# Output projection (w_out) re-chunked into k-halves of 512 columns, with each PSUM accumulation split over two units

A Trainium2 kernel in Tile, reviewed for correctness before it was run.

## The reference

~~~python
import math
import jax, jax.numpy as jnp
from jax import lax
import numpy as np
D_MODEL = 1024
BATCH = 1
SEQ = 512
DEPTH = 1
HEAD_DIM = 64
FOX_HEADS = 8
FOX_WIDTH = FOX_HEADS * HEAD_DIM
DIFF_HEADS = 4
DIFF_QK_WIDTH = DIFF_HEADS * 2 * HEAD_DIM
DIFF_V_DIM = 2 * HEAD_DIM
DIFF_V_WIDTH = DIFF_HEADS * DIFF_V_DIM
IN_WIDTH = 3 * FOX_WIDTH + FOX_HEADS + 2 * DIFF_QK_WIDTH + DIFF_V_WIDTH + 2 * D_MODEL
MEM_LEN = 256
CROSS_HEADS = 4
CROSS_WIDTH = CROSS_HEADS * HEAD_DIM
N_GROUPS = 4
EXPERTS_PER_GROUP = 8
N_EXPERTS = N_GROUPS * EXPERTS_PER_GROUP
TOP_K = 2
D_FF_EXPERT = 512
MOE_BLOCK = 256
Q_BLOCK = 128
ROPE_THETA = 10000.0
NORM_EPS = 1e-6
SUBLN_EPS = 1e-5
FGATE_BIAS_INIT = 3.0
kernel_name = 'hybrid_fox_diffattn_hmoe_block'
def _rms_norm(t, g, eps=NORM_EPS):
    tf = t.astype(jnp.float32)
    tf = tf * lax.rsqrt(jnp.mean(tf * tf, axis=-1, keepdims=True) + eps)
    return (tf * g.astype(jnp.float32)).astype(t.dtype)
def _split_heads(t, n):
    b, s, w = t.shape
    return t.reshape(b, s, n, w // n).transpose(0, 2, 1, 3)
def _merge_heads(t):
    b, h, s, d = t.shape
    return t.transpose(0, 2, 1, 3).reshape(b, s, h * d)
def _in_offsets():
    sizes = (FOX_WIDTH, FOX_WIDTH, FOX_WIDTH, FOX_HEADS, DIFF_QK_WIDTH, DIFF_QK_WIDTH,
             DIFF_V_WIDTH, D_MODEL, D_MODEL)
    return [int(o) for o in np.cumsum(sizes)[:-1]]
def _rope_tables(positions, dtype):
    half = HEAD_DIM // 2
    inv_freq = ROPE_THETA ** (-jnp.arange(half, dtype=jnp.float32) * 2.0 / HEAD_DIM)
    ang = positions.astype(jnp.float32)[..., None] * inv_freq
    cos = jnp.cos(ang)[:, :, None, None, :].astype(dtype)
    sin = jnp.sin(ang)[:, :, None, None, :].astype(dtype)
    return cos, sin
def _rope(t, cos, sin):
    half = t.shape[-1] // 2
    t1, t2 = t[..., :half], t[..., half:]
    return jnp.concatenate([t1 * cos - t2 * sin, t2 * cos + t1 * sin], axis=-1)
def _causal_mask(q0, q1):
    qpos = q0 + jnp.arange(q1 - q0)
    kpos = jnp.arange(q1)
    return qpos[:, None] >= kpos[None, :]
def _fox_attention(q, k, v, log_f):
    c = jnp.cumsum(log_f, axis=-1)
    scale = HEAD_DIM ** -0.5
    n_q = q.shape[2]
    outs = []
    for blk in range(n_q // Q_BLOCK):
        q0, q1 = blk * Q_BLOCK, (blk + 1) * Q_BLOCK
        s = jnp.einsum('bhqd,bhkd->bhqk', q[:, :, q0:q1], k[:, :, :q1]).astype(jnp.float32) * scale
        s = s + c[:, :, q0:q1, None] - c[:, :, None, :q1]
        s = jnp.where(_causal_mask(q0, q1), s, -jnp.inf)
        p = jax.nn.softmax(s, axis=-1).astype(v.dtype)
        outs.append(jnp.einsum('bhqk,bhkd->bhqd', p, v[:, :, :q1]))
    return jnp.concatenate(outs, axis=2)
def _diff_attention(q1, q2, k1, k2, v, lam):
    scale = HEAD_DIM ** -0.5
    n_q = q1.shape[2]
    outs = []
    for blk in range(n_q // Q_BLOCK):
        q0, qe = blk * Q_BLOCK, (blk + 1) * Q_BLOCK
        mask = _causal_mask(q0, qe)
        s1 = jnp.einsum('bhqd,bhkd->bhqk', q1[:, :, q0:qe], k1[:, :, :qe]).astype(jnp.float32) * scale
        s2 = jnp.einsum('bhqd,bhkd->bhqk', q2[:, :, q0:qe], k2[:, :, :qe]).astype(jnp.float32) * scale
        p1 = jax.nn.softmax(jnp.where(mask, s1, -jnp.inf), axis=-1)
        p2 = jax.nn.softmax(jnp.where(mask, s2, -jnp.inf), axis=-1)
        a = (p1 - lam * p2).astype(v.dtype)
        outs.append(jnp.einsum('bhqk,bhkd->bhqd', a, v[:, :, :qe]))
    return jnp.concatenate(outs, axis=2)
def _cross_attention(hx, hm, w_q, w_kv, w_o):
    b, m = hm.shape[0], hm.shape[1]
    q = _split_heads(hx @ w_q, CROSS_HEADS)
    kv = (hm @ w_kv).reshape(b, m, 2, CROSS_HEADS, HEAD_DIM)
    k = kv[:, :, 0].transpose(0, 2, 1, 3)
    v = kv[:, :, 1].transpose(0, 2, 1, 3)
    s = jnp.einsum('bhsd,bhmd->bhsm', q, k).astype(jnp.float32) * HEAD_DIM ** -0.5
    p = jax.nn.softmax(s, axis=-1).astype(v.dtype)
    return _merge_heads(jnp.einsum('bhsm,bhmd->bhsd', p, v)) @ w_o
def _routed_experts(t, expert_ids, gate_w, w_gate, w_up, w_down):
    n_tok, d = t.shape
    n_assign = n_tok * TOP_K
    flat_e = expert_ids.reshape(n_assign).astype(jnp.int32)
    flat_tok = jnp.arange(n_assign, dtype=jnp.int32) // TOP_K
    flat_w = gate_w.reshape(n_assign)
    order = jnp.argsort(flat_e)
    e_sorted = flat_e[order]
    counts = jnp.zeros((N_EXPERTS,), jnp.int32).at[flat_e].add(1)
    padded = (counts + MOE_BLOCK - 1) // MOE_BLOCK * MOE_BLOCK
    pad_end = jnp.cumsum(padded)
    pad_start = pad_end - padded
    seg_start = jnp.cumsum(counts) - counts
    dest = pad_start[e_sorted] + jnp.arange(n_assign, dtype=jnp.int32) - seg_start[e_sorted]
    n_blocks = -(-n_assign // MOE_BLOCK) + N_EXPERTS
    n_rows = n_blocks * MOE_BLOCK
    row_tok = jnp.full((n_rows,), n_tok, jnp.int32).at[dest].set(flat_tok[order])
    row_w = jnp.zeros((n_rows,), t.dtype).at[dest].set(flat_w[order])
    block_start = jnp.arange(n_blocks, dtype=jnp.int32) * MOE_BLOCK
    block_expert = jnp.minimum(jnp.searchsorted(pad_end, block_start, side='right'), N_EXPERTS - 1)
    t_pad = jnp.concatenate([t, jnp.zeros((1, d), t.dtype)], axis=0)
    xs = t_pad[row_tok].reshape(n_blocks, MOE_BLOCK, d)
    def expert_block(args):
        xb, e = args
        hb = jax.nn.silu(xb @ w_gate[e]) * (xb @ w_up[e])
        return hb @ w_down[e]
    ys = lax.map(expert_block, (xs, block_expert)).reshape(n_rows, d)
    out = jnp.zeros((n_tok + 1, d), t.dtype).at[row_tok].add(ys * row_w[:, None])
    return out[:n_tok]
def _hier_moe(t, w_group, b_group, w_expert, b_expert, w_gate, w_up, w_down):
    n_tok = t.shape[0]
    group_logits = (t @ w_group + b_group).astype(jnp.float32)
    group_prob = jax.nn.softmax(group_logits, axis=-1)
    g_sel = jnp.argmax(group_logits, axis=-1)
    g_w = jnp.take_along_axis(group_prob, g_sel[:, None], axis=-1)
    exp_logits = (t @ w_expert + b_expert).astype(jnp.float32).reshape(n_tok, N_GROUPS, EXPERTS_PER_GROUP)
    sel_logits = jnp.take_along_axis(exp_logits, g_sel[:, None, None], axis=1)[:, 0]
    top_vals, top_idx = lax.top_k(sel_logits, TOP_K)
    weights = jax.nn.softmax(top_vals, axis=-1) * g_w
    expert_ids = g_sel[:, None].astype(jnp.int32) * EXPERTS_PER_GROUP + top_idx.astype(jnp.int32)
    return _routed_experts(t, expert_ids, weights.astype(t.dtype), w_gate, w_up, w_down)
def setup_inputs(seed: int = 0) -> dict:
    key = jax.random.key(seed)
    ks = jax.random.split(key, 32)
    f32 = jnp.float32
    L = DEPTH
    def nrm(k, shape, fan_in):
        return jax.random.normal(k, shape, f32) * fan_in ** -0.5
    def gain(k, shape):
        return 1.0 + 0.02 * jax.random.normal(k, shape, f32)
    return {
        'x': jax.random.normal(ks[0], (BATCH, SEQ, D_MODEL), f32),
        'mem': jax.random.normal(ks[1], (BATCH, MEM_LEN, D_MODEL), f32),
        'positions': jnp.broadcast_to(jnp.arange(SEQ, dtype=jnp.int32), (BATCH, SEQ)),
        'g_mix': gain(ks[2], (L, D_MODEL)),
        'w_in': nrm(ks[3], (L, D_MODEL, IN_WIDTH), D_MODEL),
        'b_fgate': FGATE_BIAS_INIT + 0.1 * jax.random.normal(ks[4], (L, FOX_HEADS), f32),
        'w_branch_a': nrm(ks[5], (L, FOX_WIDTH, D_MODEL), FOX_WIDTH),
        'w_branch_b': nrm(ks[6], (L, DIFF_V_WIDTH, D_MODEL), DIFF_V_WIDTH),
        'w_out': nrm(ks[7], (L, D_MODEL, D_MODEL), D_MODEL),
        'lambda_q1': 0.1 * jax.random.normal(ks[8], (L, HEAD_DIM), f32),
        'lambda_k1': 0.1 * jax.random.normal(ks[9], (L, HEAD_DIM), f32),
        'lambda_q2': 0.1 * jax.random.normal(ks[10], (L, HEAD_DIM), f32),
        'lambda_k2': 0.1 * jax.random.normal(ks[11], (L, HEAD_DIM), f32),
        'g_diff_sub': gain(ks[12], (L, DIFF_V_DIM)),
        'g_cross': gain(ks[13], (L, D_MODEL)),
        'g_mem': gain(ks[14], (L, D_MODEL)),
        'w_cq': nrm(ks[15], (L, D_MODEL, CROSS_WIDTH), D_MODEL),
        'w_ckv': nrm(ks[16], (L, D_MODEL, 2 * CROSS_WIDTH), D_MODEL),
        'w_co': nrm(ks[17], (L, CROSS_WIDTH, D_MODEL), CROSS_WIDTH),
        'g_ffn': gain(ks[18], (L, D_MODEL)),
        'w_group': nrm(ks[19], (L, D_MODEL, N_GROUPS), D_MODEL),
        'b_group': 0.01 * jax.random.normal(ks[20], (L, N_GROUPS), f32),
        'w_expert': nrm(ks[21], (L, D_MODEL, N_EXPERTS), D_MODEL),
        'b_expert': 0.01 * jax.random.normal(ks[22], (L, N_EXPERTS), f32),
        'w_exp_gate': nrm(ks[23], (L, N_EXPERTS, D_MODEL, D_FF_EXPERT), D_MODEL),
        'w_exp_up': nrm(ks[24], (L, N_EXPERTS, D_MODEL, D_FF_EXPERT), D_MODEL),
        'w_exp_down': nrm(ks[25], (L, N_EXPERTS, D_FF_EXPERT, D_MODEL), D_FF_EXPERT),
        'g_final': gain(ks[26], (D_MODEL,)),
    }
def reference(x, mem, positions, g_mix, w_in, b_fgate, w_branch_a, w_branch_b, w_out,
              lambda_q1, lambda_k1, lambda_q2, lambda_k2, g_diff_sub, g_cross, g_mem,
              w_cq, w_ckv, w_co, g_ffn, w_group, b_group, w_expert, b_expert,
              w_exp_gate, w_exp_up, w_exp_down, g_final):
    b, s, d = x.shape
    cos, sin = _rope_tables(positions, x.dtype)
    offsets = _in_offsets()
    for l in range(DEPTH):
        lambda_init = 0.8 - 0.6 * math.exp(-0.3 * l)
        h = _rms_norm(x, g_mix[l])
        fq, fk, fv, f_logit, dq, dk, dv, gate_a, gate_b = jnp.split(h @ w_in[l], offsets, axis=-1)
        log_f = jax.nn.log_sigmoid((f_logit + b_fgate[l]).astype(jnp.float32)).transpose(0, 2, 1)
        y_a = _fox_attention(_split_heads(fq, FOX_HEADS), _split_heads(fk, FOX_HEADS),
                             _split_heads(fv, FOX_HEADS), log_f)
        y_a = _merge_heads(y_a)
        dq = _rope(dq.reshape(b, s, DIFF_HEADS, 2, HEAD_DIM), cos, sin)
        dk = _rope(dk.reshape(b, s, DIFF_HEADS, 2, HEAD_DIM), cos, sin)
        lam = (jnp.exp(jnp.sum(lambda_q1[l].astype(jnp.float32) * lambda_k1[l].astype(jnp.float32)))
               - jnp.exp(jnp.sum(lambda_q2[l].astype(jnp.float32) * lambda_k2[l].astype(jnp.float32)))
               + lambda_init)
        y_b = _diff_attention(dq[:, :, :, 0].transpose(0, 2, 1, 3), dq[:, :, :, 1].transpose(0, 2, 1, 3),
                              dk[:, :, :, 0].transpose(0, 2, 1, 3), dk[:, :, :, 1].transpose(0, 2, 1, 3),
                              _split_heads(dv, DIFF_HEADS), lam)
        y_b = _merge_heads(_rms_norm(y_b, g_diff_sub[l], SUBLN_EPS) * (1.0 - lambda_init))
        merged = (jax.nn.sigmoid(gate_a) * (y_a @ w_branch_a[l])
                  + jax.nn.sigmoid(gate_b) * (y_b @ w_branch_b[l]))
        x = x + merged @ w_out[l]
        x = x + _cross_attention(_rms_norm(x, g_cross[l]), _rms_norm(mem, g_mem[l]),
                                 w_cq[l], w_ckv[l], w_co[l])
        hm = _rms_norm(x, g_ffn[l]).reshape(b * s, d)
        x = x + _hier_moe(hm, w_group[l], b_group[l], w_expert[l], b_expert[l],
                          w_exp_gate[l], w_exp_up[l], w_exp_down[l]).reshape(b, s, d)
    return _rms_norm(x, g_final)
_drawn_inputs = setup_inputs
def setup_inputs(seed=0):
    import zlib
    import numpy as np
    out = dict(_drawn_inputs(seed))
    spreads = {}
    factors = {'lambda_k1': 8.0,
     'lambda_q2': 8.0,
     'g_diff_sub': 2.8,
     'g_cross': 8.0,
     'g_mem': 5.702,
     'b_group': 24.784,
     'b_expert': 50.448,
     'g_final': 7.822,
     'g_ffn': 8.0}
    for name, (base, spread) in spreads.items():
        noise = np.random.default_rng([zlib.crc32(name.encode()), seed]).standard_normal(out[name].shape)
        drawn = base * np.exp(spread * noise) if base else spread * noise
        out[name] = __import__('jax').numpy.asarray(drawn.astype(out[name].dtype))
    for name, factor in factors.items():
        out[name] = (out[name] * factor).astype(out[name].dtype)
    return out
~~~

## The kernel before

This version passed the check below.

Parts that the change does not touch are left out, as marked.

~~~python
import math
from contextlib import ExitStack
from fractions import Fraction
import concourse.bass as bass
import concourse.tile as tile
from concourse import mybir
from concourse.bass import ds
from concourse._compat import with_exitstack
F32 = mybir.dt.float32
F32R = mybir.dt.float32r
BF = mybir.dt.bfloat16
I32 = mybir.dt.int32
AF = mybir.ActivationFunctionType
OP = mybir.AluOpType
AX = mybir.AxisListType
P = 128
D = 1024
S = 512
NT = S // P
KD = D // P
MEM = 256
NE = 32
CAP = 64
QUAD = 4
NEG = -1.0e30
NPG = 18
NLD = 3
NPG2 = 4
RING = 15
EARLY = {10: "Z", 11: "Y"}
FF = 512
# ... lines 32 to 40 left out
):
    nc = tc.nc
    V, A, PE, G = nc.vector, nc.scalar, nc.tensor, nc.gpsimd
    cp = ctx.enter_context(tc.tile_pool(name="cp", bufs=1))
    pgp = ctx.enter_context(tc.tile_pool(name="pgp", bufs=NPG))
    ps = ctx.enter_context(tc.tile_pool(name="ps", bufs=1, space=bass.MemoryType.PSUM))
    ctx.enter_context(tc.manual_schedule())
    wstack, cstack = ExitStack(), ExitStack()
    c2 = cstack.enter_context(tc.tile_pool(name="c2", bufs=1, side="right"))
    c1 = wstack.enter_context(tc.tile_pool(name="c1", bufs=1))
    wk = wstack.enter_context(tc.tile_pool(name="wk", bufs=2))
    def page(shape, dt, name):
        return pgp.tile(list(shape), dt, name=name, tag="pg")
    bufs = {"w": 7, "pt": 5, "xn": 3, "tiny": 32, "ld": NLD}
    def work(shape, dt, name, tag="w"):
        return wk.tile(list(shape), dt, name=name, tag=tag, bufs=bufs[tag])
# ... lines 57 to 62 left out
    def bank(name, tag):
        return ps.tile([P, 512], F32, name=name, tag=tag, bufs={"a": 2, "s": 4, "y": 2}[tag])
# ... lines 65 to 68 left out
    X = [page([P, 2, D], F32, f"x{i}") for i in range(2)]
    def xt(t):
        return X[t // 2][:, t % 2]
    def gvec(src, name, tag="xn"):
# ... lines 73 to 76 left out
    for j in range(2):
        nc.sync.dma_start(xt(0)[:, 512 * j:512 * j + 512], xv[:, 0, 512 * j:512 * j + 512])
    gb = gvec(g_mix, "gb_mix")
    class Stream:
        def __init__(self):
            self.spec, self.raw, self.hl = [], {}, {}
            self.loaded = self.done = self.next = 0
            self.lazy = False
# ... lines 85 to 89 left out
        def load(self, upto):
            while self.loaded < min(upto, 2 * len(self.spec), self.done + self.ahead.get(self.loaded // 2, NLD)):
                i, j = divmod(self.loaded, 2)
                src, k, n = self.spec[i]
                sl = slice(j * k // 2, (j + 1) * k // 2)
# ... lines 95 to 105 left out
        def split(self, upto):
            while self.done < min(upto, 2 * len(self.spec)):
                i, j = divmod(self.done, 2)
                self.load(self.done + 1)
                _, k, n = self.spec[i]
                if j == 0:
                    self.hl[i] = [self.new.get((i, u), page)([P, k, n], F32R, f"w{u}{i}") for u in "hl"]
                hi, lo = self.hl[i]
                sl = slice(j * k // 2, (j + 1) * k // 2)
                split(hi[:, sl], lo[:, sl], self.raw[self.done], G if self.done in self.pool else V)
                self.done += 1
                self.load(self.done + 4)
        def use(self, i, j=0):
            self.split(2 * i + 1 + j)
            self.next = 2 * i + 3 + j
            if not self.lazy:
                self.more()
            return self.hl[i]
        def more(self):
            self.split(self.next)
    def split(hi, lo, src, E=V):
        A.activation(hi, src, AF.Copy)
        E.tensor_tensor(lo, src, hi.bitcast(F32), op=OP.subtract)
    W = Stream()
# ... lines 130 to 145 left out
    W.load(1)
    nc.sync.dma_start(xt(1), xv[:, 1])
    W.load(2)
    for t in range(2, NT):
        nc.sync.dma_start(xt(t), xv[:, t])
    jp = c1.tile([P, P], F32, name="jp")
    G.iota(jp, pattern=[[1, P]], base=0, channel_multiplier=-1, allow_small_or_imprecise_dtypes=True)
    identf = cp.tile([P, P], F32, name="identf")
    V.tensor_scalar(identf, jp, 0.0, None, op0=OP.is_equal)
    epsd = cp.tile([P, 1], F32, name="epsd")
    G.memset(epsd, 1e-6)
    onesf = c1.tile([P, P], F32, name="onesf")
    G.memset(onesf, 1.0)
    onesb = c2.tile([P, P], BF, name="onesb")
    G.memset(onesb, 1.0)
    lg_r = c1.tile([P, KD, 8], F32, name="lg_r")
    def small(src, shape, apl, name, dt=F32):
        t = c1.tile(shape, dt, name=name)
# ... lines 164 to 168 left out
    lamv = c1.tile([P, 4, 64], F32, name="lamv")
# ... lines 170 to 173 left out
    gcc = c1.tile([P, KD], F32, name="gcc")
    nc.gpsimd.dma_start(gcc, g_cross[0].rearrange("(k p) -> p k", p=P))
    gfc = cp.tile([P, KD], F32, name="gfc")
    nc.gpsimd.dma_start(gfc, g_ffn[0].rearrange("(k p) -> p k", p=P))
    gfn = cp.tile([P, KD], F32, name="gfn")
    nc.gpsimd.dma_start(gfn, g_final.rearrange("(k p) -> p k", p=P))
    wr = c2.tile([P, KD, 36], F32, name="wr")
    nc.gpsimd.dma_start(wr[:, :, 0:4], w_group[0].rearrange("(k p) n -> p k n", p=P))
    nc.gpsimd.dma_start(wr[:, :, 4:36], w_expert[0].rearrange("(k p) n -> p k n", p=P))
    br = c2.tile([P, 36], F32, name="br")
# ... lines 184 to 240 left out
    def t4(dst, src, n=4):
        for j in range(n):
            PE.transpose(dst[:, j * P:(j + 1) * P], src[:, j * P:(j + 1) * P], identf)
    def mm3(o, lh, ll, rh, rl, first, last):
        PE.matmul(o, lh, rh, start=first, stop=False)
        PE.matmul(o, lh, rl, start=False, stop=False)
        PE.matmul(o, ll, rh, start=False, stop=last)
    def gemm(o, nk, lh, ll, rh, rl, mid=None):
        for k in range(nk):
            if mid is not None and 2 * k == nk:
                mid()
            mm3(o, lh(k), ll(k), rh(k), rl(k), k == 0, k == nk - 1)
    HH = [page([P, 4, S], F32R, f"hh{q}") for q in range(2)]
    HL = [page([P, 4, S], F32R, f"hl{q}") for q in range(2)]
# ... lines 255 to 257 left out
    def nat_unit(chunk, t, dst, d0, name, nt=1, mid=None):
        wh, wl = W.use(chunk, t // 2)
        o = bank(f"{name}p{t}", "a")
        for i in range(nt):
            sl = slice((t + i) * P, (t + i + 1) * P)
            gemm(o[:, 256 * i:256 * i + 256], KD, lambda k: hk(HH, k, sl), lambda k: hk(HL, k, sl),
                 lambda k: wh[:, k, :], lambda k: wl[:, k, :], mid)
        return lambda: A.activation(dst[:, t:t + nt, d0:d0 + 256],
                                    o[:, 0:256 * nt].rearrange("p (t d) -> p t d", d=256), AF.Copy)
    def t_unit(chunk, j, evac, name):
        wh, wl = W.use(chunk, j)
        o = bank(f"{name}p{j}", "a")
        sl = slice(j * P, (j + 1) * P)
        gemm(o, KD, lambda k: wh[:, k, sl], lambda k: wl[:, k, sl], lambda k: hk(HH, k), lambda k: hk(HL, k))
        return lambda: evac(j, o)
    xn = [rms(xt(0), gb, "nx0", 2)]
    def h_trans(t):
        pts = []
# ... lines 276 to 284 left out
    def h_next(t):
        pts = h_trans(t)
        r = rms_stat(xt(t + 1), f"nx{t + 1}") if t + 1 < NT else None
        h_split(t, pts)
        if r is not None:
            xn.append(rms(xt(t + 1), gb, f"nx{t + 1}", r=r))
    warm = bank("warm", "a")
    for i in range(14):
# ... lines 293 to 295 left out
    h_split(0, pts)
    xn.append(rms(xt(1), gb, "nx1"))
    W.split(2)
    W.lazy = True
# ... lines 300 to 307 left out
    lg = c1.tile([P, KD, 16], F32R, name="lg")
# ... lines 309 to 317 left out
    def fox_unit(c, w, j):
        if c not in fqk:
            fqk[c] = [page([P, 2, 2, S], F32R, f"fqk{c}{u}") for u in "hl"]
        h, l = (t[:, w, j] for t in fqk[c])
        sc = 0.125 if w == 0 else 1.0
# ... lines 323 to 344 left out
    trif = c1.tile([P, P], F32, name="trif")
    V.tensor_scalar(trif, jp, 0.0, None, op0=OP.is_ge)
    identb = c1.tile([P, P], BF, name="identb")
    V.tensor_scalar(identb, jp, 0.0, None, op0=OP.is_equal)
    maskb = c1.tile([P, P], BF, name="maskb")
    V.tensor_scalar(maskb, jp, 0.0, NEG, op0=OP.is_gt, op1=OP.mult)
    ltb = c2.tile([P, P], BF, name="ltb")
    V.tensor_scalar(ltb, jp, 0.0, None, op0=OP.is_ge)
    cT = big("cT", (64, S), F32R)
    jm = c1.tile([64, 8], F32, name="jm")
    G.iota(jm, pattern=[[-1, 8]], base=0, channel_multiplier=1, allow_small_or_imprecise_dtypes=True)
    jm2 = c1.tile([64, 8], F32, name="jm2")
    V.tensor_scalar(jm2, jm, 0.0, -1.0, op0=OP.is_equal, op1=OP.mult)
    V.tensor_scalar(jm, jm, 32.0, -1.0, op0=OP.is_equal, op1=OP.mult)
    sel8 = c1.tile([64, 8], F32R, name="sel8")
# ... lines 360 to 367 left out
    cq = c1.tile([P, NT, 8], F32, name="cq")
# ... lines 369 to 384 left out
    def rotary_angles():
# ... lines 386 to 393 left out
        MAGIC = 1.5 * 2.0 ** 23
# ... lines 395 to 398 left out
        G.tensor_scalar(k, k, -MAGIC, None, op0=OP.add)
        kh, kp = scratch(1), scratch(2)
        G.tensor_scalar(kh, k, 1024 * MAGIC, None, op0=OP.add)
        G.tensor_scalar(kh, kh, -1024 * MAGIC, None, op0=OP.add)
        G.tensor_tensor(k, k, kh, op=OP.subtract)
        rest = turn
        for i in range(4):
            p = cut(float(rest), 11 if i < 3 else 24)
            rest -= Fraction(p)
            for part in (kh, k):
                G.tensor_scalar(kp, part, p, None, op0=OP.mult)
                G.tensor_tensor(ang, ang, kp, op=OP.subtract)
# ... lines 411 to 442 left out
    lam = c1.tile([P, 1], F32, name="lam")
    gs8 = c1.tile([P, 1], F32, name="gs8")
# ... lines 445 to 455 left out
    YAH = page([P, 4, S], F32R, "yah")
    YAL = page([P, 4, S], F32R, "yal")
# ... lines 458 to 528 left out
    swp = c1.tile([P, P], F32R, name="swp")
# ... lines 530 to 534 left out
    def rope_unit(g, w, j):
        if g not in dqk:
            dqk[g] = [page([P, 2, 2, S], F32R, f"dqk{g}{u}") for u in "hl"]
        h, l = (t[:, w, j] for t in dqk[g])
        nm = f"r{g}{w}{j}"
# ... lines 540 to 553 left out
    YB = {}
# ... lines 555 to 639 left out
    M = {}
# ... lines 641 to 665 left out
    def kv_unit(i, j):
        if "k" not in M:
            M["k"] = page([P, 4, MEM], F32R, "kch")
            M["v"] = c2.tile([P, 2, MEM], F32, name="cv")
        wh, wl = W.use(c_kv[i], j)
        o = bank(f"kv{i}{j}", "a")[:, 0:256]
        sl = slice(j * P, (j + 1) * P)
        if i == 0:
            gemm(o, KD, lambda k: wh[:, k, sl], lambda k: wl[:, k, sl], lambda k: M["h"][:, k, :],
                 lambda k: M["l"][:, k, :])
        else:
            gemm(o, KD, lambda k: M["h"][:, k, sl], lambda k: M["l"][:, k, sl], lambda k: wh[:, k, :],
                 lambda k: wl[:, k, :])
        if i == 0:
            return lambda: split(M["k"][:, j], M["k"][:, 2 + j], o)
# ... lines 681 to 694 left out
    GT = {}
    def gate_unit(br_, c, j):
        key = (br_, c // 2)
        if key not in GT:
            GT[key] = page([P, 4, S], F32, f"g{br_}{c // 2}")
        d = GT[key][:, 2 * (c % 2) + j]
        return t_unit((c_ga, c_gb)[br_][c], j, lambda j, o: A.activation(d, o, AF.Tanh, scale=0.5), f"w{br_}{c}")
    MH, ML = {}, {}
    def branch_unit(br_, c, j):
        wh, wl = W.use((c_wa, c_wb)[br_][c], j // 2)
        YH, YL = (YAH, YAL) if br_ == 0 else (YB["h"], YB["l"])
        o = bank(f"br{br_}{c}{j}", "a")
        sl = slice(j * P, (j + 1) * P)
        gemm(o, 4, lambda k: wh[:, k, sl], lambda k: wl[:, k, sl], lambda k: YH[:, k, :], lambda k: YL[:, k, :])
        def evac():
            ga = GT[br_, c][:, j]
            V.scalar_tensor_tensor(ga, ga, 1.0, o, op0=OP.add, op1=OP.mult)
            if br_ == 0:
                return
            if not MH:
                for i in range(2):
                    MH[i] = page([P, KD, S // 2], F32R, f"mh{i}")
                    ML[i] = page([P, KD, S // 2], F32R, f"ml{i}")
            V.tensor_tensor(ga, ga, GT[0, c][:, j], op=OP.add)
            for i in range(2):
                sl = slice(i * S // 2, (i + 1) * S // 2)
                A.activation(MH[i][:, 4 * c + j], ga[:, sl], AF.Copy, scale=0.5)
                V.scalar_tensor_tensor(ML[i][:, 4 * c + j], ga[:, sl], 0.5, MH[i][:, 4 * c + j].bitcast(F32),
                                       op0=OP.mult, op1=OP.subtract)
        return evac
    units = []
    dv = None
    def u_fv1():
        for t in range(0, NT, 2):
            units.append(lambda t=t: nat_unit(c_fv[1], t, fv, 256, "fv1", 2))
    def u_dv(c):
        for t in range(0, NT, 2):
            units.append(lambda t=t: nat_unit(c_dv[c], t, dv, 256 * c, f"dv{c}", 2))
    u_fv1()
    for w in range(2):
        for j in range(2):
            units.append(lambda w=w, j=j: fox_unit(1, w, j))
    for w in range(2):
        for j in range(2):
            units.append(lambda w=w, j=j: rope_unit(0, w, j))
    u_dv(0)
    for w in range(2):
        for j in range(2):
            units.append(lambda w=w, j=j: rope_unit(1, w, j))
    u_dv(1)
    for br_ in range(2):
        for c in range(4):
            for j in range(2):
                if (br_, c) == (1, 3):
                    units.append(lambda j=j: mem_trans(j))
                units.append(lambda br_=br_, c=c, j=j: gate_unit(br_, c, j))
            if (br_, c) == (0, 3):
                units.append(lambda: mem_load())
            if (br_, c) == (1, 0):
                units.append(lambda: mem_stat())
            if (br_, c) in ((1, 1), (1, 2)):
                units.append(lambda c=c: mem_norm(c - 1))
            if (br_, c) == (1, 3):
                for i in range(2):
                    for j in range(2):
                        units.append(lambda i=i, j=j: kv_unit(i, j))
            if c % 2 == 1:
                for j in range(4):
                    units.append(lambda br_=br_, c=c, j=j: branch_unit(br_, c // 2, j))
    wov = w_out[0].rearrange("(k p) n -> p k n", p=P)
    c_wo = [W.add(wov[:, :, 256 * c:256 * c + 256], KD, 256) for c in range(4)]
    c_cq = W.add(w_cq[0].rearrange("(k p) n -> p k n", p=P), KD, 256)
    W.scale[c_cq] = gcc
    c_co = W.add(w_co[0].rearrange("(k p) n -> p k n", p=P), 2, D)
    W.ahead = {c_wo[2]: 4, c_wo[3]: 3, c_cq: 2, c_co: 2}
    W.land = dict.fromkeys(W.ahead)
    units.reverse()
    its = [Fox(pr, b) for pr in range(4) for b in range(NT)] + [Diff(g, b) for g in range(2) for b in range(NT)]
    def unit():
        ev = None
        while ev is None:
            ev = units.pop()()
        return ev
    prev = fin = done = rows = None
    W.lazy = True
    Fox(0, 0).prep()
    for n, it in enumerate(its):
        it.scores()
        it.soft()
        while late:
            late.pop(0)()
        fe = rows() if rows is not None else None
        ev = unit()
        if fe is not None:
            fe()
        fin2 = prev.av() if prev is not None else None
        if n == 1:
            swap_matrix()
        if n == 2:
            rotary_angles()
        if n == 3:
            rotary_tables()
        if n == 4:
            lam_calc()
        if n == 5:
            rotary_spread()
        if n == 7:
            dv = page([P, NT, 512], F32, "dv")
        it.combine()
        if fin is not None and isinstance(done, Diff):
            done.scale()
        W.more()
        if isinstance(it, Diff):
            ev()
            while late:
                late.pop(0)()
            ev = unit()
            W.more()
        it.trans()
        if isinstance(it, Diff):
            it.copy()
            ev()
        else:
            ev()
            it.copy()
        rows = fin
        if isinstance(it, Fox) and it.b == NT - 1 and it.pr < 3:
            Fox(it.pr + 1, 0).prep()
        if n == 15:
            YB["h"] = page([P, 4, S], F32R, "ybh")
            YB["l"] = page([P, 4, S], F32R, "ybl")
        done, prev, fin = prev, it, fin2
    W.lazy = False
    fe = rows()
    ev = unit()
    fe()
    fin2 = prev.av()
    ev()
    ev = unit()
    ev()
    ev = unit()
    prev.scale()
    fe = fin2()
    ev()
    fe()
    while units:
        unit()()
        if len(units) == 4:
            X = [page([P, 2, D], F32, f"xr{i}") for i in range(2)]
            for i in range(2):
                nc.sync.dma_start(X[i], xv[:, 2 * i:2 * i + 2])
        if len(units) < 4:
            W.split(2 * c_wo[1] + 2 - len(units))
    A.preload_act_table_set("natural_log_exp_and_others")
    wstack.close()
    pg2 = ctx.enter_context(tc.tile_pool(name="pg2", reuse_waits="tile", bufs=NPG2))
    gq = ctx.enter_context(tc.tile_pool(name="gq", reuse_waits="tile", bufs=1))
    wk = wstack.enter_context(tc.tile_pool(name="wk2", reuse_waits="tile", bufs=2))
    bufs = {"w": 1, "tiny": 32, "q": 2, "qt": 1, "y": 1, "hT": 2, "R": NT}
    def page2(shape, dt, name):
        return pg2.tile(list(shape), dt, name=name, tag="pg2")
    W.new[c_co, "h"] = page2
    def out_unit(t, c, *more):
        wh, wl = W.hl[c_wo[c]]
        o = {}
        for u in (t, *more):
            o[u] = bank(f"wop{c}{u}", "a")[:, 0:256]
            for k in range(KD - 1 if more else KD):
                out_part(o[u], u, wh, wl, k)
        for u in (t, *more):
            if more:
                out_part(o[u], u, wh, wl, KD - 1)
            xs = xt(u)[:, 256 * c:256 * c + 256]
            V.tensor_tensor(xs, o[u], xs, op=OP.add)
    def out_part(o, t, wh, wl, k):
        sl = slice(t % 2 * P, (t % 2 + 1) * P)
        mm3(o, MH[t // 2][:, k, sl], ML[t // 2][:, k, sl], wh[:, k, :], wl[:, k, :], k == 0, k == KD - 1)
    CX = {}
    def x_stat(t, name, pool=False):
        CX[name, t] = rms_stat(xt(t), f"{name}{t}", pool)
    def cross_trans(t):
        CX["h", t] = c = page2([P, 2, KD, P], F32R, f"chl{t}")
        pts = [bank(f"tc{t}{q}", "s") for q in range(2)]
        for q in range(2):
            t4(pts[q], xt(t)[:, q * 512:(q + 1) * 512])
        for q in range(2):
            split(c[:, 0, 4 * q:4 * q + 4], c[:, 1, 4 * q:4 * q + 4], pts[q].rearrange("p (a b) -> p a b", b=P))
    def cross_q(t):
        c = CX["h", t]
        wh, wl = W.hl[c_cq]
        o = bank(f"cq{t}", "a")[:, 0:256]
        gemm(o, KD, lambda k: c[:, 0, k], lambda k: c[:, 1, k], lambda k: wh[:, k, :], lambda k: wl[:, k, :])
        CX["q", t] = q = work([P, 256], F32, f"cqn{t}", "q")
        A.activation(q, o, AF.Copy, scale=CX["nc", t])
    def cross_qt(t):
        pt = bank(f"cqt{t}", "s")
        t4(pt, CX["q", t], 2)
        CX["qt", t] = q = work([P, 2, 2, P], F32R, f"cqT{t}", "qt")
        split(q[:, 0], q[:, 1], pt[:, 0:256].rearrange("p (a b) -> p a b", b=P))
    def cross_scores(t):
        CX["s", t] = banks = [bank(f"cs{t}{i}", "s") for i in range(2)]
        q, k = CX["qt", t], M["k"]
        for m in range(2):
            for u, w in ((0, 0), (0, 1), (1, 0)):
                for i in range(2):
                    r = slice(64 * i, 64 * i + 64)
                    PE.matmul(banks[i][:, m * MEM:(m + 1) * MEM], q[r, u, m], k[r, 2 * w + m], start=(m + u + w == 0),
                              stop=(u == 1), skip_group_check=True)
    def cross_soft(t):
        mx = tiny([P, 4], f"cmx{t}")
        CX["l", t] = ls = tiny([P, 4], f"cls{t}")
        CX["pp", t] = pp = page2([P, 2, 2, S], F32, f"cp{t}")
        CX["p", t] = p = [pp[:, 0, i].rearrange("p (m k) -> p m k", m=2) for i in range(2)]
        for i in range(2):
            b = CX["s", t][i]
            V.tensor_reduce(mx[:, 2 * i:2 * i + 2], b.rearrange("p (m k) -> p m k", m=2), axis=AX.X, op=OP.max,
                            negate=True)
            for m in range(2):
                A.activation(p[i][:, m, :], b[:, m * MEM:(m + 1) * MEM], AF.Exp, bias=mx[:, 2 * i + m:2 * i + m + 1],
                             accum_out=ls[:, 2 * i + m:2 * i + m + 1])
    def cross_scale(t):
        ri = tiny([P, 4], f"cri{t}")
        V.reciprocal(ri, CX["l", t])
        for i in range(2):
            p = CX["p", t][i]
            for m in range(2):
                V.tensor_scalar(p[:, m], p[:, m], ri[:, 2 * i + m:2 * i + m + 1], None, op0=OP.mult)
    def cross_ptrans(t):
        CX["pt", t] = r = []
        for i in range(2):
            b = bank(f"cpt{t}{i}", "s")
            t4(b, CX["p", t][i].rearrange("p m k -> p (m k)"))
            w = CX["pp", t][:, 1, i]
            (V.tensor_copy if i == 0 else A.copy)(w, b)
            r.append(w)
    def cross_av(t):
        yo = bank(f"cy{t}", "y")
        for m in range(2):
            for j in range(2):
                for i in range(2):
                    h = 2 * m + i
                    PE.matmul(yo[64 * i:64 * i + 64, m * P:m * P + P], M["v"][:, j, h * 64:h * 64 + 64],
                              CX["pt", t][i][:, (2 * m + j) * P:(2 * m + j + 1) * P], start=(m + j == 0), stop=(j == 1),
                              skip_group_check=True)
        CX["yT", t] = y = work([P, 2, 2, P], F32R, f"cyT{t}", "y")
        split(y[:, 0], y[:, 1], yo[:, 0:256].rearrange("p (a b) -> p a b", b=P))
    def cross_out(t):
        wh, wl = W.hl[c_co]
        y = CX["yT", t]
        for c in range(2):
            o = bank(f"co{t}{c}", "a")
            sl = slice(512 * c, 512 * c + 512)
            gemm(o, 2, lambda k: y[:, 0, k], lambda k: y[:, 1, k], lambda k: wh[:, k, sl], lambda k: wl[:, k, sl])
            xs = xt(t)[:, sl]
            V.tensor_tensor(xs, o, xs, op=OP.add)
    L = cp.tile([P, NT, 36], F32, name="L")
    def ffn_split(t):
        if t % 2 == 0:
            for u in "hl":
                CX[u, t // 2] = page([P, 2, D], F32R, f"hn{u}{t // 2}")
        h, l = CX["h", t // 2][:, t % 2], CX["l", t // 2][:, t % 2]
        r = CX["nf", t]
        A.activation(h, xt(t), AF.Copy, scale=r)
        V.scalar_tensor_tensor(l, xt(t), r, h.bitcast(F32), op0=OP.mult, op1=OP.subtract)
    def ffn_stat(t):
        x_stat(t, "nf", True)
    def x_trans(t):
        CX["hT", t] = hT = work([P, KD, P], F32, f"hT{t}", "hT")
        for q in range(2):
            pt = bank(f"tr{t}{q}", "s")
            t4(pt, xt(t)[:, q * 512:(q + 1) * 512])
            (V.tensor_copy if q == 0 else A.copy)(hT[:, 4 * q:4 * q + 4].rearrange("p a b -> p (a b)"), pt)
    def router(t):
# ... lines 968 to 978 left out
    def iota(shape, pattern, base, mult, name, pool=cp):
        t = pool.tile(shape, F32, name=name)
# ... lines 981 to 986 left out
    ge64 = c2.tile([P, 1], F32, name="ge64")
    G.tensor_scalar(ge64, slot_p, 64.5, -64.0, op0=OP.is_gt, op1=OP.mult)
    G.tensor_tensor(slot_p, slot_p, ge64, op=OP.add)
    identr = cp.tile([NE, NE], BF, name="identr")
    G.tensor_copy(identr, identf[0:NE, 0:NE])
    Mb = c2.tile([P, NT, NE], BF, name="Mb")
    Wh = [cp.tile([P, NT, NE], F32, name=f"Wh{i}") for i in range(2)]
    mm_ = cp.tile([P, NT, 3], F32, name="mm_")
    def route(t):
        R = work([P, 4, NE + 4], F32, f"R{t}", "R")
# ... lines 997 to 1028 left out
        if t not in routes:
            routes[t] = route(t)
        routes[t].pop(0)()
    rk = cp.tile([P, NT, NE], F32, name="rk")
    GQ, XG = {}, {}
    def ranks(t):
        if t == 0:
            CX["pr"] = bank("pr", "y")
        for u in range(t + 1):
            PE.matmul(CX["pr"][:, t * NE:(t + 1) * NE], ltb if u == t else onesb, Mb[:, u], start=(t == 0),
                      stop=(u == t), skip_group_check=True)
        V.tensor_tensor(rk[:, t], CX["pr"][:, t * NE:(t + 1) * NE], Mb[:, t], op=OP.mult)
    def onehot(q, t):
        if t == 0:
            GQ[q] = gq.tile([P, NT, QUAD, CAP], F32R, name="G", tag="G")
        V.tensor_tensor(GQ[q][:, t], rk[:, t, QUAD * q:QUAD * q + QUAD, None].to_broadcast([P, QUAD, CAP]),
                        slot_f[:, None, :].to_broadcast([P, QUAD, CAP]), op=OP.is_equal)
    def gather(q, kb, t, o, first):
        for u in "hl":
            PE.matmul(o, CX[u, t // 2][:, t % 2, kb * P:(kb + 1) * P], GQ[q][:, t].rearrange("p e s -> p (e s)"),
                      start=(first and u == "h"), stop=(t == NT - 1 and u == "l"), skip_group_check=True)
    def gather0(t, i):
        if t == 0 and i == 0:
            CX["g0"] = [bank(f"ga{i}", "s") for i in range(4)]
        o = CX["g0"][i].rearrange("p (j s) -> p j s", j=2)
        for j in range(2):
            gather(0, 2 * i + j, t, o[:, j], t + j == 0)
    class Experts:
        def __init__(self):
            self.pages, self.pool, self.next = {}, {}, 0
            self.early = {}
        def fetch(self, new, e, i):
            if i < 4:
                t, w = new([P, 2, 2, FF], F32, f"gu{i}"), w_gu
            else:
                t, w, i = new([P, 2, 2, FF], F32, f"dn{i}"), w_dn, i - 4
            src = w[e, i] if isinstance(e, int) else w[ds(e, 1), i].rearrange("o p n -> (o p) n")
            nc.sync.dma_start(t.rearrange("p a b f -> p (a b f)"), src)
            return t
        def load(self, new):
            while self.next in EARLY:
                self.next += 1
            if self.next < 6 * NE:
                self.pool[self.next] = new
                self.one(self.next, new)
                self.next += 1
        def one(self, n, new):
            p, r = divmod(n, 12)
            a, i = (r // 4, r % 4) if r < 8 else (r % 2, 4 + (r - 8) // 2)
            if n < 6 * NE - 4:
                self.pages[2 * p + a, i] = self.fetch(new, 2 * p + a, i)
                return
            self.pages[2 * p + a, i] = new([P, 2, 2, FF], F32, f"dn{i}")
            if n < 6 * NE - 1:
                return
            es = (2 * p, 2 * p + 1)
            for j in range(2):
                for i in (4, 5):
                    for k in (slice(0, 1), slice(1, 2)) if (j, i) == (1, 5) else (slice(0, 2),):
                        for e in es:
                            src = w_dn[e, i - 4].rearrange("p (j k f) -> p j k f", j=2, k=2)
                            nc.sync.dma_start(self.pages[e, i][:, j, k], src[:, j, k])
        def used(self, *ns):
            for n in ns:
                if n != max(EARLY):
                    self.load(self.pool[n])
    EX = Experts()
    for c in range(4):
        W.use(c_wo[c], 1)
        if c == 0:
            out_unit(0, c, 1)
        else:
            out_unit(0, c)
            out_unit(1, c)
    W.split(2 * c_cq + 2)
    for step in """T0 N0 U20 Q0 U21 K0 T1 N1 U30 U22 W Q1 S0 M0 K1 U23 U31 N2 T2 S1 P0 Q2 M1 U32 A0 U33 K2 T3 O0 N3 S2
        M2 Q3 P1 X0 K3 F0 A1 S3 M3 P2 R0 O1 L0 P3 F1 z0.0 A2 X1 z0.1 A3 O2 z0.2 z0.3 R1 O3 L1 z0.4 z0.5 z1.0
        E E E E H0 z0.6 H1 z1.1 z1.2 F3 X2 z0.7 z0.8 z1.3 z1.4 z0.9 z0.10 z1.5 z0.11 z1.6 z1.7 z0.12 z0.13 F2 z1.8
        R2 X3 L2 r0 z1.9 o0 H2 z2.0 z1.10 z1.11 z2.1 z1.12 z2.2 z2.3 z2.4 z1.13 R3 g0.0 z2.5 z2.6 r1 L3 z2.7
        z2.8 g0.1 z3.0 z2.9 o1 z2.10 z3.1 g0.3 z2.11 H3 z3.2 z2.12 z2.13 g0.2 g1.3 z3.3 r2 z3.4 g1.0 g1.1
        z3.5 z3.6 o2 z3.7 z3.8 z3.9 g1.2 z3.10 z3.11 g2.0 z3.12 z3.13 g2.1 g2.3 r3 g2.2 o3""".split():
        f, t = step[0], int(step[1]) if len(step) > 1 else 0
        if f == "U":
            out_unit(t, int(step[2]))
        elif f == "E":
            EX.load(page)
        elif f == "W":
            W.split(2 * c_co + 2)
        elif f == "z":
            route_step(t)
        elif f == "g":
            gather0(t, int(step[3]))
        elif f == "M":
            cross_soft(t)
            cross_scale(t)
        else:
            {"N": lambda t: x_stat(t, "nc"), "F": ffn_stat, "r": ranks, "o": lambda t: onehot(0, t), "X": x_trans, "T": cross_trans, "Q": cross_q, "K": cross_qt, "S": cross_scores, "P": cross_ptrans,
             "A": cross_av, "O": cross_out, "H": ffn_split, "R": router,
             "L": router_t}[f](t)
    for n in range(len(EX.pool), RING):
        EX.load(page2 if 10 <= n < 10 + NPG2 else page)
    pr = CX["pr"]
    for u in range(NT):
        PE.matmul(pr[:, NT * NE:NT * NE + NE], onesb, Mb[:, u], start=False, stop=(u == NT - 1),
                  skip_group_check=True)
    whl = cp.tile([P, NT, NE, 2], F32R, name="whl")
    cnti = cp.tile([1, NE + 1], I32, name="cnti")
    wstack.close()
    cstack.close()
    mk = ctx.enter_context(tc.tile_pool(name="mk", reuse_waits="tile", bufs=2))
    def mt(shape, name, dt=F32, bufs=2):
        return mk.tile(list(shape), dt, name=name, tag=name, bufs=bufs)
    for n, tag in EARLY.items():
        EX.pool[n] = lambda shape, dt, name, tag=tag: mt(shape, tag, dt, 1)
        EX.one(n, EX.pool[n])
    def weights():
        ge = mt([P, NT, 4], "ge", bufs=1)
        V.tensor_tensor(ge, L[:, :, 0:4], mm_[:, :, 2:3].to_broadcast([P, NT, 4]), op=OP.subtract)
        A.activation(ge, ge, AF.Exp)
        gw = mt([P, NT], "gw", bufs=1)
        V.tensor_reduce(gw, ge, axis=AX.X, op=OP.add)
        ex = mt([P, NT], "ex", bufs=1)
        V.tensor_tensor(ex, mm_[:, :, 1], mm_[:, :, 0], op=OP.subtract)
        A.activation(ex, ex, AF.Exp)
        V.scalar_tensor_tensor(gw, ex, 1.0, gw, op0=OP.add, op1=OP.mult)
        V.reciprocal(gw, gw)
        V.tensor_tensor(ex, gw, ex, op=OP.mult)
        for o, w in zip(Wh, (gw, ex)):
            V.tensor_tensor(o, o, w[:, :, None].to_broadcast([P, NT, NE]), op=OP.mult)
        V.tensor_tensor(Wh[0], Wh[0], Wh[1], op=OP.add)
        split(whl[:, :, :, 0], whl[:, :, :, 1], Wh[0])
        cnt = mt([1, NE + 1], "cnt", F32, 1)
        V.tensor_copy(cnt[:, 0:NE], pr[0:1, NT * NE:NT * NE + NE])
        V.tensor_reduce(cnt[:, NE:NE + 1], pr[0:1, NT * NE:NT * NE + NE], axis=AX.X, op=OP.max)
        V.tensor_copy(cnti, cnt)
    WS = {}
    mA = mt([P, 5, 256], "A", F32, 1)
    def gather_out(q, kb, o):
        if kb == 0:
            XG[q] = XG[q - 1] if q else page([P, KD, QUAD * CAP], F32, "xg")
        A.activation(XG[q][:, kb], o, AF.Copy, scale=gfc[:, kb:kb + 1])
    def gather_all(q, kb):
        o = bank(f"ga{kb}", "s")[:, 0:QUAD * CAP]
        for t in range(NT):
            gather(q, kb, t, o, t == 0)
        gather_out(q, kb, o)
    def slot_weights(q):
        o = bank("ws", "s")
        for i in range(2):
            for t in range(NT):
                PE.matmul(o[:, 4 * i:4 * i + 4], GQ[q][:, t, 2 * i:2 * i + 2].rearrange("p e s -> p (e s)"),
# ... lines 1180 to 1208 left out
    def down_out(y, ws, rows, y2=None, js=(0, 1)):
# ... lines 1210 to 1214 left out
        return yh[rows], yl[rows]
    at = xt
    def combine(y, oh, t):
        banks = [bank(f"cb{j}", "s") for j in range(2)]
# ... lines 1219 to 1221 left out
        for j in range(2):
            sl = slice(512 * j, 512 * j + 512)
            xs = at(t)[:, sl]
            V.tensor_tensor(xs, banks[j], xs, op=OP.add)
    rkT = mA[0:NE, 3].bitcast(BF)
    def slots_t(p):
# ... lines 1228 to 1239 left out
    def overflow():
        spare = NPG2 - sum(EX.pool[n] is page2 for n in range(6 * NE - 8, 6 * NE))
        mreg = nc.values_load(cnti[0:1, NE:NE + 1], min_val=0, max_val=S)
        with tc.If(mreg > CAP):
            with tc.For_i(0, NE, 1) as e:
                ce = nc.values_load(cnti[0:1, ds(e, 1)], min_val=0, max_val=S)
                with tc.If(ce > CAP):
# ... lines 1247 to 1255 left out
                    for c in range(1, S // CAP):
                        with tc.If(ce > c * CAP):
# ... lines 1258 to 1262 left out
                            for kb in range(KD):
                                o = bank("gao", "s")[:, 0:CAP]
                                for t in range(NT):
                                    for u in "hl":
                                        PE.matmul(o, CX[u, t // 2][:, t % 2, kb * P:(kb + 1) * P], g[:, t],
                                                  start=(t == 0 and u == "h"), stop=(t == NT - 1 and u == "l"))
# ... lines 1269 to 1302 left out
    def gain_rows():
# ... lines 1304 to 1308 left out
        gfin.append(gq.tile([P, D], F32, name="gfin", tag="G"))
# ... lines 1310 to 1314 left out
    for p in range(NE // 2):
        q, qi = divmod(p, 2)
        more = q + 1 < NE // QUAD
        final = not more and qi == 1
        h = []
        for a in range(2):
# ... lines 1321 to 1332 left out
            h.append(silu_mul(gu, mA[:, 4 * a], mA[:, 4 * a]))
            if a == 0 and more and qi == 0 and p > 0:
                for t in range(NT):
                    onehot(q + 1, t)
# ... lines 1337 to 1341 left out
        if p == 0:
            slot_weights(0)
            for t in range(NT):
                onehot(1, t)
        late = more and qi == 1
        for t in range(NT):
            if late:
# ... lines 1349 to 1378 left out
    def half_sum(t):
        b = bank(f"cl{t}", "sass"[t])
        rows(b, t, 0, True)
        xs = at(t)[:, 0:512]
        V.tensor_tensor(xs, b, xs, op=OP.add)
    def half_stat(t):
        xs = at(t)[:, 0:512]
        if t < NT // 2:
            A.activation(junk, xs, AF.Square, accum_out=st[:, t, 0:1])
        else:
            V.tensor_tensor_reduce(junk2, xs, xs, 1.0, 0.0, OP.mult, OP.add, st[:, t, 0:1])
        G.tensor_scalar(st[:, t, 2:3], st[:, t, 0:1], 1.0 / D, 1e-6, op0=OP.mult, op1=OP.add)
    def half_gain(t):
        xs = at(t)[:, 0:512]
        G.tensor_tensor(xs, xs, gfin[0][:, 0:512], op=OP.mult)
    def last(t):
        if t == NT - 1:
# ... lines 1396 to 1401 left out
    def factor(t):
        s1, q, _, r0, v, w, r = (st[:, t, i:i + 1] for i in range(1, 8))
        E = V if t in (0, NT - 1) else G
# ... lines 1405 to 1446 left out
_INV_FREQ = (
# ... lines 1448 to 1456 left out
_INS = ['x', 'mem', 'positions', 'g_mix', 'w_in', 'b_fgate', 'w_branch_a', 'w_branch_b', 'w_out', 'lambda_q1', 'lambda_k1', 'lambda_q2', 'lambda_k2', 'g_diff_sub', 'g_cross', 'g_mem', 'w_cq', 'w_ckv', 'w_co', 'g_ffn', 'w_group', 'b_group', 'w_expert', 'b_expert', 'g_final']
_OUTS = [((1, 512, 1024), 'float32')]
def kernel(**inputs):
# ... lines 1460 to 1471 left out
    for name in _INS + ['inv_freq', 'w_gu', 'w_dn']:
        a = _np.ascontiguousarray(given[name])
        arrays[f"in_{name}_dram"] = a
        args.append(nc.dram_tensor(f"in_{name}_dram", a.shape, _mybir.dt.from_np(a.dtype), kind="ExternalInput").ap())
    for i, (shape, dtype) in enumerate(_OUTS):
        dt = _mybir.dt.from_np(_np.dtype(dtype))
        args.append(nc.dram_tensor(f"out_{i}_dram", shape, dt, kind="ExternalOutput").ap())
# ... lines 1479 to 1484 left out
~~~

## The change

The w_out stream is cut into four chunks of 4 k-tiles by 512 columns instead of 8 k-tiles by 256 columns. Each matmul of the output projection then streams 512 columns and fills a whole PSUM bank, which halves the matmul count and the residual adds. A token tile's column half is accumulated in one bank over two units, `kh` 0 and 1. The step names `U20`..`U33` keep their places and are decoded with `divmod`, and `out_first` delays the last k-tile of the first two tiles as the old code did.

~~~diff
--- before.py
+++ after.py
@@ -761,9 +761,9 @@
             if c % 2 == 1:
                 for j in range(4):
                     units.append(lambda br_=br_, c=c, j=j: branch_unit(br_, c // 2, j))
     wov = w_out[0].rearrange("(k p) n -> p k n", p=P)
-    c_wo = [W.add(wov[:, :, 256 * c:256 * c + 256], KD, 256) for c in range(4)]
+    c_wo = [W.add(wov[:, 4 * kh:4 * kh + 4, 512 * c:512 * c + 512], 4, 512) for c in range(2) for kh in range(2)]
     c_cq = W.add(w_cq[0].rearrange("(k p) n -> p k n", p=P), KD, 256)
     W.scale[c_cq] = gcc
     c_co = W.add(w_co[0].rearrange("(k p) n -> p k n", p=P), 2, D)
     W.ahead = {c_wo[2]: 4, c_wo[3]: 3, c_cq: 2, c_co: 2}
@@ -853,23 +853,33 @@
     bufs = {"w": 1, "tiny": 32, "q": 2, "qt": 1, "y": 1, "hT": 2, "R": NT}
     def page2(shape, dt, name):
         return pg2.tile(list(shape), dt, name=name, tag="pg2")
     W.new[c_co, "h"] = page2
-    def out_unit(t, c, *more):
-        wh, wl = W.hl[c_wo[c]]
-        o = {}
-        for u in (t, *more):
-            o[u] = bank(f"wop{c}{u}", "a")[:, 0:256]
-            for k in range(KD - 1 if more else KD):
-                out_part(o[u], u, wh, wl, k)
-        for u in (t, *more):
-            if more:
-                out_part(o[u], u, wh, wl, KD - 1)
-            xs = xt(u)[:, 256 * c:256 * c + 256]
-            V.tensor_tensor(xs, o[u], xs, op=OP.add)
-    def out_part(o, t, wh, wl, k):
+    OB = {}
+    def out_unit(t, c, kh):
+        if kh == 0:
+            OB[t] = bank(f"wop{c}{t}", "a")
+        wh, wl = W.hl[c_wo[2 * c + kh]]
+        for k in range(4):
+            out_part(t, kh, k, wh, wl)
+        if kh == 1:
+            out_add(t, c)
+    def out_part(t, kh, k, wh, wl):
         sl = slice(t % 2 * P, (t % 2 + 1) * P)
-        mm3(o, MH[t // 2][:, k, sl], ML[t // 2][:, k, sl], wh[:, k, :], wl[:, k, :], k == 0, k == KD - 1)
+        mm3(OB[t], MH[t // 2][:, 4 * kh + k, sl], ML[t // 2][:, 4 * kh + k, sl], wh[:, k, :], wl[:, k, :],
+            kh + k == 0, kh + k == 4)
+    def out_add(t, c):
+        xs = xt(t)[:, 512 * c:512 * c + 512]
+        V.tensor_tensor(xs, OB[t], xs, op=OP.add)
+    def out_first():
+        for t in range(2):
+            OB[t] = bank(f"wop0{t}", "a")
+            for kh in range(2):
+                for k in range(4 - kh):
+                    out_part(t, kh, k, *W.hl[c_wo[kh]])
+        for t in range(2):
+            out_part(t, 1, 3, *W.hl[c_wo[1]])
+            out_add(t, 0)
     CX = {}
     def x_stat(t, name, pool=False):
         CX[name, t] = rms_stat(xt(t), f"{name}{t}", pool)
     def cross_trans(t):
@@ -1092,15 +1102,15 @@
             for n in ns:
                 if n != max(EARLY):
                     self.load(self.pool[n])
     EX = Experts()
-    for c in range(4):
-        W.use(c_wo[c], 1)
-        if c == 0:
-            out_unit(0, c, 1)
-        else:
-            out_unit(0, c)
-            out_unit(1, c)
+    for i in range(4):
+        W.use(c_wo[i], 1)
+        if i == 1:
+            out_first()
+        if i > 1:
+            out_unit(0, 1, i - 2)
+            out_unit(1, 1, i - 2)
     W.split(2 * c_cq + 2)
     for step in """T0 N0 U20 Q0 U21 K0 T1 N1 U30 U22 W Q1 S0 M0 K1 U23 U31 N2 T2 S1 P0 Q2 M1 U32 A0 U33 K2 T3 O0 N3 S2
         M2 Q3 P1 X0 K3 F0 A1 S3 M3 P2 R0 O1 L0 P3 F1 z0.0 A2 X1 z0.1 A3 O2 z0.2 z0.3 R1 O3 L1 z0.4 z0.5 z1.0
         E E E E H0 z0.6 H1 z1.1 z1.2 F3 X2 z0.7 z0.8 z1.3 z1.4 z0.9 z0.10 z1.5 z0.11 z1.6 z1.7 z0.12 z0.13 F2 z1.8
@@ -1108,9 +1118,9 @@
         z2.8 g0.1 z3.0 z2.9 o1 z2.10 z3.1 g0.3 z2.11 H3 z3.2 z2.12 z2.13 g0.2 g1.3 z3.3 r2 z3.4 g1.0 g1.1
         z3.5 z3.6 o2 z3.7 z3.8 z3.9 g1.2 z3.10 z3.11 g2.0 z3.12 z3.13 g2.1 g2.3 r3 g2.2 o3""".split():
         f, t = step[0], int(step[1]) if len(step) > 1 else 0
         if f == "U":
-            out_unit(t, int(step[2]))
+            out_unit(t, *divmod(int(step[2]), 2))
         elif f == "E":
             EX.load(page)
         elif f == "W":
             W.split(2 * c_co + 2)
~~~

## The check

The check is the build for the chip, then a run in the instruction-level simulator with its race detector on. The run must end, and the outputs must be finite and agree with the reference within bounds. The ways it can end:

A. it passes
B. a data race: two accesses to the same memory (SBUF, PSUM or DRAM) that nothing orders, a PSUM bank conflict among them
C. a semaphore race: a wait that different increments can meet, or an increment or clear that is not ordered with a wait and can change what the wait sees
D. deadlock or hang: instructions wait on each other for ever, whether the build finds the cycle, the simulator stops, or the run times out
E. NaN or inf turns up in an output or on the way
F. wrong values: finite, but they differ from the reference by more than the check allows
G. a read of memory that was never written or still holds another tile's data, or an access out of bounds
H. the build refuses the kernel: no space, an operand or instruction that the hardware rules do not allow, or a check of the builder such as low-precision accumulation
I. the chip stops the program with an error

## The review, before the run

**Chunk indices and shapes.** `c_wo` is built with `c` outer and `kh` inner, so chunk `2 * c + kh` is what `W.hl[c_wo[2 * c + kh]]` fetches. `divmod(int(step[2]), 2)` gives the same pair. A chunk is still 2048 elements per partition, and `slice(j * k // 2, ...)` gives two k-tiles per half. `branch_unit` already uses weights of 4 k-tiles. Safe.

**Accumulation flags.** `kh + k == 0` holds only at (0,0), and `kh + k == 4` only at (1,3), because `kh` 0 stops at k = 3. There is one start and one stop per bank, and k runs 0..7 in the old order. `4 * kh + k` indexes MH and ML correctly. In `out_first`, `range(4 - kh)` leaves only (1,3) for the second loop. Numerics are unchanged.

**Operand limits.** The output is 512 fp32, exactly one bank. The add reads one PSUM and one SBUF operand. Safe.

**Weights ready.** `W.use(c_wo[i], 1)` splits both halves, and both `c_wo[0]` and `c_wo[1]` are split before `out_first`. Each chunk's last reader is the same step as before (`U30`, `U31`, `U32`, `U33`), so page lifetimes do not lengthen there. Safe.

**X ready.** Tiles 0 and 1 are complete after i = 3, before `T0`. Tile 2 is complete at `U23`, before `N2 T2`. Tile 3 is complete at `U33`, before `T3`. Safe.

**PSUM slots, the least trusted place.** The old `out_unit` opened and drained its bank within one step. The new one opens it at `kh == 0` and keeps it until `out_add` at `kh == 1`, which may be several steps later. Tag "a" has two slots: `bufs={"a": 2, "s": 4, "y": 2}`. The tags add up to 8, and the PSUM page of the Trainium skill gives 8 banks per partition, so there is no spare.

Holders of "a", step by step:
- i = 1: `wop00` and `wop01` are opened and drained. Two slots, fine.
- i = 2: `wop10` and `wop11` are opened. i = 3 drains both, and only splits come between. Fine.
- `U20` opens `wop02`, `Q0` takes the other slot for `cq0` and drains it, and `U21` drains `wop02`. Fine.
- `U30` opens `wop03`, which `U31` must finish. One slot is held.
- `U22` opens `wop12`, which `U23` must finish. Both slots are held.
- `W` only splits weights.
- `Q1` runs `bank(f"cq{t}", "a")`, a third live tile for two slots.

The first matmul of `cq1` must wait until `wop03` or `wop12` is released. Release needs that tile's last reader, the `V.tensor_tensor(xs, OB[t], xs, op=OP.add)` issued in `U31` or `U23`. That add needs four more k-tiles of PE matmuls.

In the step string those matmuls come after `Q1`: `U30 U22 W Q1 S0 M0 K1 U23 U31`. The kernel runs under `tc.manual_schedule()`, so the PE stream should keep the written order. `Q1` then waits for matmuls queued behind it on the same engine, and neither can advance. `K1` also sits ahead of `U23` on PE and depends on `Q1` through `CX["q", 1]`. The cycle does not depend on timing or on which slot is chosen. The build should report it when it assigns slots.

The only escape is a scheduler free to lift `U23` or `U31` above `Q1`. Their inputs are ready, so a reordering scheduler could do it, but the hand-written step order and `manual_schedule` argue against that.

After this point the "a" use is clean. `Q2` comes when both banks are drained, `U32` to `U33` encloses only `A0` ("y"), and `O0` follows `U33`.

**Races.** Tile supplies the waits on banks and on X. No new unordered pair was found.

Chances: A 8%, B 1%, C 1%, D 84%, E 0.5%, F 1.5%, G 2%, H 1.5%, I 0.5%.

Forecast: D.

## The result

The version deadlocked.

~~~text
DeadlockException: Deadlock detected!
Tile cq1_4186 (needed by I-4187, InstMatmult from kernel.py::245) is waiting for a slot of tag 'a' of pool 'ps' (bufs=2); all of that tag's slots are held by wop03_4154, wop12_4167.
If the tiles on a line above must be live at the same time, raise bufs= for their tag or give some of them another tag.
  line 1489, in kernel: with _tile.TileContext(nc) as tc:
~~~

## The repair

A later version passed the same check. Against the failing version:

~~~diff
--- before.py
+++ after.py
@@ -1105,19 +1105,19 @@
     EX = Experts()
     for i in range(4):
         W.use(c_wo[i], 1)
         if i == 1:
             out_first()
         if i > 1:
             out_unit(0, 1, i - 2)
             out_unit(1, 1, i - 2)
     W.split(2 * c_cq + 2)
-    for step in """T0 N0 U20 Q0 U21 K0 T1 N1 U30 U22 W Q1 S0 M0 K1 U23 U31 N2 T2 S1 P0 Q2 M1 U32 A0 U33 K2 T3 O0 N3 S2
+    for step in """T0 N0 U20 Q0 U21 K0 T1 N1 U30 W Q1 U31 S0 M0 K1 U22 U23 N2 T2 S1 P0 Q2 M1 U32 A0 U33 K2 T3 O0 N3 S2
         M2 Q3 P1 X0 K3 F0 A1 S3 M3 P2 R0 O1 L0 P3 F1 z0.0 A2 X1 z0.1 A3 O2 z0.2 z0.3 R1 O3 L1 z0.4 z0.5 z1.0
         E E E E H0 z0.6 H1 z1.1 z1.2 F3 X2 z0.7 z0.8 z1.3 z1.4 z0.9 z0.10 z1.5 z0.11 z1.6 z1.7 z0.12 z0.13 F2 z1.8
         R2 X3 L2 r0 z1.9 o0 H2 z2.0 z1.10 z1.11 z2.1 z1.12 z2.2 z2.3 z2.4 z1.13 R3 g0.0 z2.5 z2.6 r1 L3 z2.7
         z2.8 g0.1 z3.0 z2.9 o1 z2.10 z3.1 g0.3 z2.11 H3 z3.2 z2.12 z2.13 g0.2 g1.3 z3.3 r2 z3.4 g1.0 g1.1
         z3.5 z3.6 o2 z3.7 z3.8 z3.9 g1.2 z3.10 z3.11 g2.0 z3.12 z3.13 g2.1 g2.3 r3 g2.2 o3""".split():
         f, t = step[0], int(step[1]) if len(step) > 1 else 0
         if f == "U":
             out_unit(t, *divmod(int(step[2]), 2))
         elif f == "E":
~~~

## Why

**The lines.** The new `out_unit` opens a bank at `kh == 0` (`OB[t] = bank(f"wop{c}{t}", "a")`) and has it drained only at `kh == 1`, through `out_add`. Before the change, one call opened the bank, ran all eight k-tiles and added the result, so no `wop` bank stayed live from one step to the next. The step string kept its old order. With `out_unit(t, *divmod(int(step[2]), 2))` a bank now stays live across every step that stands between the two halves.

**The arithmetic.** Tag "a" has two slots (`bufs={"a": 2, "s": 4, "y": 2}`). The failing order is `T1 N1 U30 U22 W Q1 S0 M0 K1 U23 U31`.

- `U30` decodes to t = 3, c = 0, kh = 0. It opens `wop03`, which `U31` closes.
- `U22` decodes to t = 2, c = 1, kh = 0. It opens `wop12`, which `U23` closes.
- `W` only splits weights.
- `Q1` calls `bank(f"cq{t}", "a")`, which is a third live tile.

The steps before this point are within the count. `U20` holds one bank while `Q0` takes and drains the other, and `U21` then closes the first.

**Who waits for whom.** In code order, `wop03` and `wop12` are first written before `Q1`, and the matmuls and adds that finish them come after it. The waiter is the first matmul of `cq1`. The message names it as the `InstMatmult` from `kernel.py::245`. Counting on from the left-out block that ends at line 240, that is the first `PE.matmul` of `mm3`.

That matmul waits for a slot. A slot becomes free only after `V.tensor_tensor(xs, OB[t], xs, op=OP.add)` in `U31` or `U23`, and that add needs matmuls placed behind `Q1` on the same engine. The message names exactly these holders: "held by wop03_4154, wop12_4167".

**The repair.** The new order is `U30 W Q1 U31 S0 M0 K1 U22 U23`. Two steps moved.

- `U22` went from before `W` to after `K1`. This breaks the cycle: at `Q1` only `wop03` is live, so `cq1` gets the second slot and its evacuation in `cross_q` frees it.
- `U31` went from behind `U23` to directly after `Q1`, so `wop03` is closed before `wop12` is opened.

By the slot count, moving `U22` alone would already suffice: one bank is held at `Q1`, and two at `U22` with no third request before `U23` and `U31`. That is not run. Moving `U31` alone would not suffice, because both banks would still be held at `Q1`; also not run.

This is a cure. In the written order, no more than two "a" tiles are live in this stretch. The weights stay available as well: the last reader of each `w_out` chunk is still `U30`, `U31`, `U32` and `U33` in turn. Nothing else changed in the repair, so the chunk shapes, the accumulation flags, `out_first` and the decoding could stay as they were.

The message also offers a larger `bufs=`. The three tags already take 2 + 4 + 2 = 8 banks, which is all of PSUM, so a third "a" slot would have to come from "s" or "y". That is not run.

**Not settled.** The two moves ran only together. The rule by which `tc.manual_schedule()` fixes the order within an engine is not stated. That PE order was kept is inferred from the name and from the fact that the build found no way to run `U31` or `U23` first.

## On a chip

The build stops with the exception, so no program from this version reaches a chip. If this order were emitted with the same slot waits it should hang there too: the Trainium skill's page "TensorE: Matmul & The Clock Gate" says that matmuls start and end in program order, so those that free the banks could not pass the waiting one. That is reasoning from the page and the code, not run.

## The review in hindsight

The review was right in both letter and place. The deciding step was to list the holders of tag "a" along the step string instead of checking `out_unit` alone: "`U30` opens `wop03`", "`U22` opens `wop12`", then `Q1` as "a third live tile for two slots". The tool's message names the same three tiles.

It also placed the matmuls that the release needs after the waiter on the same engine, which turns a shortage of slots into a cycle. It named one thing that could have saved the version, a scheduler that lifts `U23` or `U31` above `Q1`, and gave the reason to doubt it.

Its statement that later use of "a" is clean covers the steps up to `O0`. It agrees with the repair, which left every step from `N2` on where it was and passed.

## What to carry to other kernels

When a change turns a buffer that was opened and drained in one call into one that is opened in one step and closed in a later one, recount its tag over every step that can now fall between, including users from other parts of the kernel. Walk the issue order with a list of live holders. If a request exceeds `bufs` and the last reader of every holder depends on work placed behind the waiting instruction on its engine, the order deadlocks as long as that engine keeps the written order. With all eight PSUM banks already handed out, moving the steps may be a cheaper cure than adding slots.
